# A change to a kernel

A Trainium2 kernel in Tile. Each change is traced through the code before it is run; then its result is given, and at the end why.

## The inputs

From the reference program:

~~~python
D_MODEL = 1024
BATCH = 1
SEQ = 256
DEPTH = 1
LRU_WIDTH = 512
LRU_BLOCKS = 8
LRU_BD = LRU_WIDTH // LRU_BLOCKS
LRU_C = 8.0
CONV_W = 4
DIFF_HEADS = 4
DIFF_HD = 64
DIFF_QBLK = 128
SWA_HEADS = 8
SWA_KV_HEADS = 2
SWA_GROUP = SWA_HEADS // SWA_KV_HEADS
SWA_HD = 64
WINDOW = 128
SWA_BLK = WINDOW
N_BRANCHES = 3
BRANCH_WIDTH = 512
REL_BUCKETS = 32
REL_MAX_DIST = 128
N_ATTN_HEADS = DIFF_HEADS + SWA_HEADS
N_EXPERTS = 32
TOP_K = 4
D_FF = 1024
SWIGLU_LIMIT = 7.0
SWIGLU_ALPHA = 1.702
MOE_BLK = 128
NORM_EPS = 1e-6
NEG_INF = -1e30
IN_SPLITS = (LRU_WIDTH, LRU_WIDTH,
             DIFF_HEADS * 2 * DIFF_HD, DIFF_HEADS * 2 * DIFF_HD, DIFF_HEADS * 2 * DIFF_HD,
             SWA_HEADS * SWA_HD, SWA_KV_HEADS * SWA_HD, SWA_KV_HEADS * SWA_HD,
             N_BRANCHES * D_MODEL)
IN_WIDTH = sum(IN_SPLITS)
MEM_LEN = 256
SSM_WIDTH = 512
SSM_GROUP = 16
SSM_GROUPS = SSM_WIDTH // SSM_GROUP
SSM_STATE = 64
DSA_HEADS = 8
DSA_HEAD_DIM = 64
IDX_HEADS = 4
IDX_DIM = 64
def setup_inputs(seed=0):
    out = dict(first_inputs(seed))
    for name, value in second_inputs(seed + 1).items():
        if name != "x":
            out[name + "_2"] = value
    return out
def setup_inputs(seed=0):
    import zlib
    import numpy as np
    out = dict(_drawn_inputs(seed))
    spreads = {}
    factors = {'norm_mix': 3.009,
     'lru_ba': 8.0,
     'lru_bx': 8.0,
     'diff_qnorm': 3.5,
     'diff_knorm': 8.0,
     'diff_subln': 3.221,
     'swa_qnorm': 6.079,
     'swa_knorm': 4.982,
     'swa_sinks': 5.72,
     'b1': 4.225,
     'b2': 5.015,
     'g_mem_2': 8.0,
     'lam_re_2': 200.0,
     'c_re_2': 175.616,
     'g_q_2': 30.292,
     'g_k_2': 28.281,
     'g_qm_2': 8.0,
     'g_km_2': 8.0,
     'b_expert_2': 34.092,
     'lam_im_2': 64.0,
     'log_dt_2': 64.0,
     'b_re_2': 64.0,
     'b_im_2': 64.0,
     'c_im_2': 64.0,
     'w_glu_2': 4.536,
     'g_ffn_2': 6.79,
     'b_group_2': 8.0}
    for name, (base, spread) in spreads.items():
        noise = np.random.default_rng([zlib.crc32(name.encode()), seed]).standard_normal(out[name].shape)
        drawn = base * np.exp(spread * noise) if base else spread * noise
        out[name] = jnp.asarray(drawn.astype(out[name].dtype))
    for name, factor in factors.items():
        out[name] = (out[name] * factor).astype(out[name].dtype)
    return out
~~~

## The kernel

This version passes the check below. Parts that the changes do not touch are left out, as marked.

~~~python
import math
from contextlib import ExitStack
import numpy as np
import concourse.bass as bass
import concourse.tile as tile
from concourse import mybir
from concourse._compat import with_exitstack
F32 = mybir.dt.float32
F32R = mybir.dt.float32r
BF = mybir.dt.bfloat16
I32 = mybir.dt.int32
AF = mybir.ActivationFunctionType
OP = mybir.AluOpType
AX = mybir.AxisListType
ET = mybir.EngineType
PSUM = bass.MemoryType.PSUM
# ... lines 17 to 21 left out
RMAGIC = 12582912.0
# ... lines 23 to 30 left out
def shape_constants():
    i = np.arange(128)
    inv = (1.0 / (np.float32(10000.0) ** (np.arange(0, 64, 2, dtype=np.float32) / np.float32(64)))).astype(np.float32)
    sel4 = np.zeros((128, 4))
    for j in range(4):
        sel4[32 * j, j] = 1
    parts = {
        "ident": np.eye(128), "anti": np.eye(128)[::-1], "strict": i[:, None] < i[None, :],
        "iota256": np.broadcast_to(np.arange(256), (128, 256)), "inv": np.broadcast_to(inv, (128, 32)), "sel4": sel4,
        "stack32": i[:, None] % 32 == np.arange(32)[None, :],
    }
    u = np.arange(383)
    d = 255 - u
    dd = np.clip(d, 0, 255)
    ratio = np.log(np.maximum(dd, 1).astype(np.float32) / np.float32(16)) / np.float32(math.log(128 / 16))
    large = 16 + (ratio * np.float32(16)).astype(np.int32)
    bucket = np.where(dd < 16, dd, np.minimum(large, 31))
    hot = np.zeros((33, 2, 383))
    for w, ok in enumerate((d >= 0, (d >= 0) & (d < 128))):
        hot[bucket[ok], w, u[ok]] = 1
        hot[32, w, ~ok] = 1
    return {k: np.asarray(v, np.float32) for k, v in parts.items()}, hot.reshape(33, 766).astype(np.float32)
def as_columns(v):
    return np.ascontiguousarray(np.asarray(v).reshape(-1, 128).T)
def twice(v):
    return np.tile(np.asarray(v).reshape(-1, 1), (2, 1))
def on_all(v):
    v = np.asarray(v).reshape(1, -1)
    return np.broadcast_to(v, (128, v.shape[1]))
def lay_out(g):
    consts, hot = shape_constants()
    first = {"c": as_columns(g["c"]), "norm_mix": as_columns(g["norm_mix"]), "b_ada": as_columns(g["b_ada"]),
             **{n: v for n, v in consts.items() if n != "anti"}}
    def blocks(w):
        m = np.zeros((128, 4, 128), np.float32)
# ... lines 66 to 68 left out
        return m.reshape(128, 512)
    second = {n: as_columns(g[n]) for n in ("norm_ffn", "conv_b", "conv_w", "lru_ba", "lru_bx", "lru_lambda", "diff_subln")}
# ... lines 71 to 78 left out
    e = np.arange(32)
# ... lines 80 to 83 left out
        for i, s0, m in group:
            places[i] = s0 + m
    for i, n in enumerate(places):
        rank[i] = next(order[n])
    route["key_row"], route["rank"], route["places"] = on_all(np.float32(key)), on_all(np.float32(rank)), on_all(np.float32(places))
# ... lines 89 to 95 stand in the diff
    ssm["g_km_2"] = as_columns(g["g_km_2"])
    ssm["g_q_2"] = on_all(g["g_q_2"])
    ssm["g_k_2"] = on_all(g["g_k_2"])
    route2 = {"g_ffn_2": as_columns(g["g_ffn_2"])}
    route2["b_route"] = np.concatenate([on_all(g["b_group_2"]), on_all(g["b_expert_2"])], 1)
    route2["w_route"] = np.concatenate([np.asarray(g["w_group_2"][0]), np.asarray(g["w_expert_2"][0])], 1).reshape(8, 128, 36).transpose(1, 0, 2).reshape(128, 288)
    for n in ("b_re_2", "b_im_2", "c_re_2", "c_im_2"):
        w = np.asarray(g[n][0])
        w = (w if n[0] == "b" else w.transpose(0, 2, 1)).reshape(4, 4, 2, 64, 16)
# ... lines 105 to 111 stand in the diff
    arrays = {n: np.concatenate(list(p.values()), 1) for n, p in packs.items()}
    spans = {}
    for n, p in packs.items():
        o = 0
        for k, v in p.items():
# ... lines 117 to 121 left out
def two_block_kernel(ctx: ExitStack, tc: tile.TileContext, A, spans, out, stop=None, dbg=None, only=None):
    nc = tc.nc
    PE, V, S, G = nc.tensor, nc.vector, nc.scalar, nc.gpsimd
# ... lines 125 to 136 left out
    def chunk(parts):
        i = next((i for i, r in enumerate(rings) if r[2] < r[1]), None)
# ... lines 139 to 168 left out
    packs = {}
    def load_pack(pool, name, eng):
        packs[name] = pool.tile(list(A[name].shape), F32, name=name)
# ... lines 172 to 175 left out
    def CW(name):
        pack, o, m = spans[name]
        return packs[pack][:, o:o + m]
    load_pack(const, "first", nc.sync)
    ident = CW("ident")
# ... lines 181 to 188 left out
        for _ in range(3):
# ... lines 190 to 198 left out
        V.tensor_scalar(n, n, RMAGIC, None, op0=OP.subtract)
# ... lines 200 to 211 left out
        V.scalar_tensor_tensor(y, q, 1.0, s, op0=OP.add, op1=OP.mult)
    def split(hi, lo, x, eng=None, scale=1.0, src=None):
        act(hi, x, AF.Copy, scale=scale)
        if isinstance(scale, float) and scale == 1.0:
            (eng or V).tensor_tensor(lo, x, hi.bitcast(F32), OP.subtract)
        else:
            V.scalar_tensor_tensor(lo, x, scale, hi.bitcast(F32), op0=OP.mult, op1=OP.subtract)
    class Weights:
# ... lines 220 to 228 left out
        def more(self, eng=G):
# ... lines 230 to 237 left out
        def product(self, ps, lhs, nk, done):
            hi, lo = lhs
            p = {}
            for h in range(0, nk, 4):
                for t in range(2):
                    for kk in range(4):
                        whi, wlo = self.ready[0 if t else kk]
                        k, tk = h + kk, slice(128 * t, 128 * t + 128)
# ... lines 246 to 256 left out
    class Lanes:
# ... lines 258 to 263 left out
        def quick(self, name, st):
            self.add(-1, name, st)
# ... lines 266 to 305 left out
            p = psp.tile([128, 2, 2, 128], F32, tag="tp", name="tp")
# ... lines 307 to 313 left out
            p = ps.tile([128, 512], F32, tag="tp", name="prow")
# ... lines 315 to 319 left out
    def mixer1(cx):
        ps = cx.enter_context(tc.tile_pool(name="psA", bufs=2, space=PSUM))
# ... lines 322 to 328 left out
        pa = main.enter_context(tc.tile_pool(name="pa1", bufs=1, side="right"))
# ... lines 330 to 349 left out
        with tc.tile_pool(name="t0", bufs=1, side="right") as t0:
# ... lines 351 to 364 left out
                pb = ps.tile([8, 383], F32, tag="tp", name="pb")
# ... lines 366 to 383 left out
            pc = ps.tile([128, 16], F32, tag="tp", name="pc")
# ... lines 385 to 396 left out
        pa = main.enter_context(tc.tile_pool(name="pa2", bufs=1, side="right"))
        sm = main.enter_context(tc.tile_pool(name="smA", bufs=2, side="right"))
# ... lines 399 to 408 left out
        def pair(name, tag):
# ... lines 410 to 412 left out
        lanes = Lanes(6)
# ... lines 414 to 427 left out
                p = ps.tile([128, 256], F32, tag="tp", name="pada")
# ... lines 429 to 434 left out
                p = ps.tile([128, 2], F32, tag="tp", name="pg2")
# ... lines 436 to 496 left out
            p = ps.tile([128, 4, 128], F32, tag="tp", name="tpq")
# ... lines 498 to 501 left out
        def on_tm(name, t, p):
# ... lines 503 to 524 left out
            elif name == "gr":
                q = sm.tile([128, 512], F32, tag="hq", name="hq")
                raw = sm.tile([128, 512], F32, tag="hsq", name="hsq", bufs=1)
# ... lines 528 to 534 left out
        def diff_stream(hp, b):
            yield from lanes.until("dq", "dk", "small")
            W = 128 * (b + 1)
            sc = [ps.tile([128, 2, 256], F32, tag="sc", name="sc") for _ in range(2)]
# ... lines 539 to 558 left out
            pt = ps.tile([128, 2, 2, 128], F32, tag="tp", name="tpa")
# ... lines 560 to 570 left out
            on = sm.tile([128, 256], F32, tag="on", name="on")
# ... lines 572 to 574 left out
            pt = ps.tile([128, 2, 128], F32, tag="tp", name="tpo")
# ... lines 576 to 578 left out
        def swa_stream(gp, b):
            yield from lanes.until("sq", "skv")
            W = 128 * (b + 1)
            sc = [ps.tile([128, 2, 256], F32, tag="sc", name="sc") for _ in range(2)]
# ... lines 583 to 611 left out
                pt = ps.tile([128, 2, 2, 128], F32, tag="tp", name="tpa")
# ... lines 613 to 627 left out
        def lru_stream():
# ... lines 629 to 631 left out
            cw = CW("conv_w")
# ... lines 633 to 641 left out
                p = ps.tile([128, 2, 256], F32, tag="sc", name="sc")
# ... lines 643 to 758 left out
    class Route:
# ... lines 760 to 769 left out
            self.one = pr.tile([128, 128], BF, name="one")
# ... lines 771 to 775 left out
        def turn(self, dc):
            for k2 in range(2 * dc, 2 * dc + 2):
                p = self.ps.tile([128, 2, 2, 128], F32, tag="tp", name="tp")
# ... lines 779 to 784 left out
                self.pl = self.ps.tile([128, 256], F32, tag="sc", name="pl")
# ... lines 786 to 791 left out
        def logits(self, lg, const):
# ... lines 793 to 796 left out
            m, same = (128, CW("stack32")) if n == 32 else (n, ident[0:n, 0:n])
            ls = self.pr.tile([m, 256], F32, name="rls")
            act(ls, self.pl[0:m, :], AF.Copy)
            p = self.ps.tile([128, 2, n], F32, tag="sc", name="pl2")
# ... lines 801 to 818 left out
            p = self.ps.tile([128, 2, 32], F32, tag="tp", name=tag + "pp")
# ... lines 820 to 822 left out
            pn = self.ps.tile([128, 32], F32, tag="tp", name=tag + "pn")
# ... lines 824 to 841 left out
        V.tensor_scalar(start, start, RMAGIC, None, op0=OP.add)
        V.tensor_scalar(start, start, RMAGIC, None, op0=OP.subtract)
        V.tensor_tensor_scan(end, ones.to_broadcast([128, 32]), start, 0.0, op0=OP.mult, op1=OP.add)
# ... lines 845 to 847 left out
    def static_phase(cx, name, hb, tri, wt, pos, items, groups, loads, n_up, w2_rows, up_part, bias, glu, up_shape, t_bufs, ahead, block, between=None, beside=None, finale=None, pos0=None):
# ... lines 849 to 852 left out
        iota = CW("iota256")
        def bank(tag):
            return psm.tile([128, 512], F32, tag=tag, name="p" + tag, bufs=t_bufs if tag == "t" else 1)
# ... lines 856 to 878 left out
        def turn(g, m, x, tag):
# ... lines 880 to 897 left out
        def collect(ys, p0, py, m):
            dw = 8 * m
            for d in range(128 // m):
                o_, i_ = ys[p0:p0 + m, dw * d:dw * d + dw], py[m * d:m * d + m, 0:dw]
# ... lines 902 to 909 left out
        def overflow():
# ... lines 911 to 923 left out
            with tc.For_i(0, count, 1):
# ... lines 925 to 948 left out
                py = bank("t")
# ... lines 950 to 969 left out
        for e in range(32):
# ... lines 971 to 977 left out
            for gi, p0, s0, m in segs[e]:
                if gi != gnow:
                    gnow, rows_ = gi, sum(x[2] for x in groups[gi])
# ... lines 981 to 1017 left out
            py = bank("t")
# ... lines 1019 to 1039 left out
    def setup_experts1():
# ... lines 1041 to 1046 left out
        pr = E1["route"].enter_context(tc.tile_pool(name="pr", bufs=1, side="right"))
# ... lines 1048 to 1052 left out
        E1.update(pm=pm, pr=pr, xT=xT, b1f=b1f, b1p=b1p, b2s=b2s)
# ... lines 1054 to 1079 left out
        p = ps.tile([128, 32], F32, tag="tp", name="pcr")
# ... lines 1081 to 1085 left out
    def finish_route1(ps, route):
# ... lines 1087 to 1100 left out
        pc = ps.tile([32, 1], F32, tag="tp", name="pcnt")
# ... lines 1102 to 1112 left out
        pi = ps.tile([128, 2, 32], F32, tag="tp", name="pids")
# ... lines 1114 to 1123 left out
        nm = pr.tile([128, 2], F32)
# ... lines 1125 to 1134 left out
        for _ in parts:
            pass
        pT = ps.tile([32, 2, 128], F32, tag="tp", name="pwt")
# ... lines 1138 to 1141 left out
        pp = ps.tile([32, 2, 128], F32, tag="tp", name="ppt")
# ... lines 1143 to 1146 left out
        po = ps.tile([128, 2, 2, 32], F32, tag="tp", name="porder")
# ... lines 1148 to 1154 left out
        E1.update(pos0=pos, pos=pos1, items=items, ids=id_int, b1sel=b1sel, e_col=e_col, wt=w1t, wtT=wtT, hb=route.parts, tri=route.tri)
# ... lines 1156 to 1159 left out
    def experts1(cx):
# ... lines 1161 to 1224 left out
        def finale(bank, mt):
# ... lines 1226 to 1228 left out
            for j in range(2):
                p = bank("u")
                for k in range(4):
                    PE.matmul(p[:, 128 * k:128 * k + 128], mc[:, 40 + 4 * j + k:41 + 4 * j + k].to_broadcast([128, 128]),
                              ident, start=True, stop=True)
                act(gf[:, 512 * j:512 * j + 512], p, AF.Copy)
# ... lines 1235 to 1247 left out
    def reduce_angle(n, r, ang):
        V.tensor_scalar(n, ang, 1.0 / TWO_PI, RMAGIC, op0=OP.mult, op1=OP.add)
        V.tensor_scalar(n, n, RMAGIC, None, op0=OP.subtract)
# ... lines 1251 to 1253 left out
    def sin_cos(sn, cs, r, half=3.1415925, scale=1.0):
        V.tensor_scalar(r, r, -half, half, op0=OP.max, op1=OP.min)
        act(sn, r, AF.Sin, scale=scale)
        act(cs, r, AF.Sin, scale=0.5 * scale)
        act(cs, cs, AF.Square)
        act(cs, cs, AF.Copy, scale=-2.0, bias=1.0)
    M2 = {}
    class Carve:
        def __init__(self, ap):
            self.ap, self.o = ap, 0
        def tile(self, shape, dt=F32, tag=None, name=None):
            n = int(np.prod(shape[1:]))
            v = self.ap[:, self.o:self.o + n]
            self.o += n
            if dt != F32:
                v = v.bitcast(dt)
            if len(shape) == 3:
                v = v.rearrange("p (a b) -> p a b", a=shape[1])
            return v
    def prepare2(bank):
        M2["stack"] = new_stack()
        pp = M2["stack"].enter_context(tc.tile_pool(name="pp", bufs=1))
        kmT = pp.tile([128, 4, 256], F32)
        vm = pp.tile([128, 2, 512], F32)
        rt = pp.tile([128, 3, 2, 2, 64], F32)
        cmax = pp.tile([128, 2, 256], F32)
        decay = pp.tile([128, 16], F32)
# ... lines 1281 to 1295 stand in the diff
        base = A["positions_2"]
        G.dma_start(pcol, base.rearrange("o (t p) -> p (o t)", p=128))
        prow = c1.tile([128, 256], I32)
        G.dma_start(prow, bass.AP(tensor=base.tensor, offset=base.offset, ap=[[0, 128], [1, 256]]))
        yield "vector"
        ms = c1.tile([128, 2])
        rs = c1.tile([128, 2])
        for t in range(2):
            act(mT[:, 4 * t:4 * t + 4, :].rearrange("p k d -> p (k d)"), memx[:, t, :], AF.Square, accum_out=ms[:, t:t + 1])
        rsqrt(c1, rs, ms, 1.0 / 1024, "nm")
        yield "vector"
        for t in range(2):
            V.tensor_scalar(memx[:, t, :], memx[:, t, :], rs[:, t:t + 1], None, op0=OP.mult)
        yield
        for k2 in range(4):
            p = bank("ut"[k2 % 2]).rearrange("p (k t n) -> p k t n", k=2, t=2)
            for kk in range(2):
                for t in range(2):
                    PE.transpose(p[:, kk, t, :], memx[:, t, 128 * (2 * k2 + kk):128 * (2 * k2 + kk) + 128], ident)
            for kk in range(2):
                k = 2 * k2 + kk
                V.tensor_scalar(mT[:, k, :], p[:, kk].rearrange("p a b -> p (a b)"), CW("g_mem_2")[:, k:k + 1], None, op0=OP.mult)
            if k2 % 2:
                yield
        for c in range(4):
            w = load_cols(A["w_mem_kv_2"][0], 256 * c, 256)
            p = bank("u").rearrange("p (t n) -> p t n", t=2)
            for t in range(2):
                for k in range(8):
                    PE.matmul(p[:, t, :], mT[:, k, 128 * t:128 * t + 128], w[:, k, :], start=(k == 0), stop=(k == 7))
            if c >= 2:
                act(vm[:, :, 256 * (c - 2):256 * (c - 2) + 256], p, AF.Copy)
            else:
                sq, q = memx[:, 0, 0:512], memx[:, 0, 512:1024]
                act(sq, p.rearrange("p t n -> p (t n)"), AF.Square)
                ms, rs = c1.tile([128, 4]), c1.tile([128, 4])
                V.tensor_reduce(ms, sq.rearrange("p (h d) -> p h d", d=128), AX.X, OP.add)
                rsqrt(c1, rs, ms, 1.0 / 128, "hr")
                V.tensor_tensor(q.rearrange("p (h d) -> p h d", d=128), p.rearrange("p t (h d) -> p (t h) d", d=128),
                                rs.unsqueeze(2).to_broadcast([128, 4, 128]), OP.mult)
                yield
                pt = bank("t")
                for i in range(4):
                    PE.transpose(pt[:, 128 * i:128 * i + 128], q[:, 128 * i:128 * i + 128], ident)
                for t in range(2):
                    act(kmT[:, 2 * c:2 * c + 2, 128 * t:128 * t + 128], pt[:, 256 * t:256 * t + 256].rearrange("p (h n) -> p h n", h=2),
                        AF.Copy, scale=CW("g_km_2"))
            yield "vector" if c == 3 else None
        c1 = Carve(memx[:, 1, :])
        halves = []
        for src, n in ((prow, 256), (pcol, 2)):
            for op, v in ((OP.arith_shift_right, 16), (OP.bitwise_and, 65535)):
                hf = c1.tile([128, n])
# ... lines 1349 to 1352 left out
        d1 = memx[:, 0, 0:256]
        d2 = memx[:, 0, 256:512]
        for t in range(2):
            V.tensor_scalar(d1, halves[0], halves[2][:, t:t + 1], 65536.0, op0=OP.subtract, op1=OP.mult)
            V.tensor_scalar(d2, halves[1], halves[3][:, t:t + 1], None, op0=OP.subtract)
            V.tensor_tensor(d1, d1, d2, OP.add)
            V.tensor_scalar(d1, d1, 0.0, 2.0, op0=OP.is_le, op1=OP.mult)
            V.tensor_scalar(cmax[:, t, :], d1, -1.0, 3e38, op0=OP.add, op1=OP.mult)
            yield "vector"
        posf = c1.tile([128, 2])
        V.tensor_copy(posf, pcol)
        ang, n_, sn, cs = (c1.tile([128, 2, 32]) for _ in range(4))
# ... lines 1365 to 1368 left out
        sin_cos(sn, cs, ang)
        yield "vector"
        for h in range(2):
            V.tensor_copy(rt[:, 0, :, 0, 32 * h:32 * h + 32], cs)
            V.tensor_scalar(rt[:, 0, :, 1, 32 * h:32 * h + 32], sn, 2.0 * h - 1.0, None, op0=OP.mult)
        for i, gn_ in ((1, "g_q_2"), (2, "g_k_2")):
            g_ = CW(gn_)
            for t in range(2):
                V.tensor_tensor(rt[:, i, t, 0, :], rt[:, 0, t, 0, :], g_, OP.mult)
                for h in range(2):
# ... lines 1379 to 1385 stand in the diff
        yield "vector"
        lr, li = CW("lam_re_2"), CW("lam_im_2")
        V.tensor_tensor(xr_, lr, dt, OP.mult)
        V.tensor_tensor(thr, li, dt, OP.mult)
        expm1_small(c1, q_, s2, xr_, "xr")
        yield "vector"
        V.scalar_tensor_tensor(decay, q_, 1.0, s2, op0=OP.add, op1=OP.mult)
        V.tensor_tensor(em1, q_, s2, OP.mult)
        V.tensor_scalar(s2, s2, -1.0, None, op0=OP.add)
        V.tensor_tensor(em1, em1, s2, OP.add)
# ... lines 1396 to 1398 left out
        V.tensor_scalar(turn_hi, thr, 32768.0 / TWO_PI, RMAGIC, op0=OP.mult, op1=OP.add)
        V.tensor_scalar(turn_hi, turn_hi, RMAGIC, 1.0 / 32768, op0=OP.subtract, op1=OP.mult)
        V.scalar_tensor_tensor(turn_lo, turn_hi, -PI_1, thr, op0=OP.mult, op1=OP.add)
        V.scalar_tensor_tensor(turn_lo, turn_hi, -PI_2, turn_lo, op0=OP.mult, op1=OP.add)
        V.tensor_scalar(turn_lo, turn_lo, 1.0 / TWO_PI, None, op0=OP.mult)
        V.tensor_tensor(turn, turn_hi, turn_lo, OP.add)
        act(sn2, thr, AF.Sin)
        yield "vector"
        act(cm, thr, AF.Sin, scale=0.5)
        V.tensor_tensor(cm, cm, cm, OP.mult)
        V.tensor_scalar(cm, cm, -2.0, None, op0=OP.mult)
        V.tensor_tensor(nre, em1, cm, OP.mult)
        V.tensor_tensor(nre, nre, em1, OP.add)
        V.tensor_tensor(nre, nre, cm, OP.add)
        V.tensor_tensor(nim, decay, sn2, OP.mult)
        V.tensor_tensor(den, lr, lr, OP.mult)
        V.tensor_tensor(em1, li, li, OP.mult)
        V.tensor_tensor(den, den, em1, OP.add)
        V.reciprocal(den, den)
        yield "vector"
        V.tensor_tensor(cre, nre, lr, OP.mult)
        V.tensor_tensor(em1, nim, li, OP.mult)
        V.tensor_tensor(cre, cre, em1, OP.add)
        V.tensor_tensor(cre, cre, den, OP.mult)
        V.tensor_tensor(cim, nim, lr, OP.mult)
        V.tensor_tensor(em1, nre, li, OP.mult)
# ... lines 1425 to 1450 stand in the diff
        if "stack" not in M2:
# ... lines 1452 to 1458 stand in the diff
        load_pack(pa, "third", S)
        hT = [pa.tile([128, 8, 256], F32R, name=f"hU{i}") for i in range(2)]
        gqm = pa.tile([128, 1], F32)
# ... lines 1462 to 1469 stand in the diff
            act(sq[:, :n], p, AF.Square)
            ms = sm.tile([128, nh], F32, tag="hms", name="hms")
            V.tensor_reduce(ms, sq[:, :n].rearrange("p (h d) -> p h d", d=dh), AX.X, OP.add)
            rs = sm.tile([128, nh], F32, tag="hrs", name="hrs")
            rsqrt(sm, rs, ms, 1.0 / dh, "hr")
            V.tensor_tensor(q, p.rearrange("p (h d) -> p h d", d=dh), rs.unsqueeze(2).to_broadcast([128, nh, dh]), OP.mult)
        w_in = A["w_in_2"][0]
        names = ("ssm", "dsa", "mem")
# ... lines 1478 to 1490 left out
        with tc.tile_pool(name="t1", bufs=1, side="right") as t1:
            x2 = dram.tile([128, 2, 1024], F32)
            G.dma_start(x2, xres)
            for part in range(4):
                W.more()
                transpose_feats(ps, xres, lambda k, i_: split(hT[0][:, k, :], hT[1][:, k, :], i_, scale=CW("g_mix_2")[:, k:k + 1]), (part,))
# ... lines 1497 to 1499 left out
            for t in range(2):
                act(square, xres[:, t, :], AF.Square, accum_out=ms[:, t:t + 1])
# ... lines 1502 to 1504 left out
        if stop == "pre2":
            dump(hT, kmT, vm, rt, cmax, decay, BT)
            return True
        pa = main.enter_context(tc.tile_pool(name="pc2", bufs=1, side="right"))
        sm = main.enter_context(tc.tile_pool(name="smC", bufs=2, side="right"))
        merged = xres
        kT = pa.tile([128, 1, 256], F32)
        qiT = pa.tile([128, 3, 256], F32)
# ... lines 1513 to 1520 stand in the diff
            o[name] = [pa.tile([128, 4, 256], F32R, tag=f"oo{i}", name=f"oo{i}", bufs=2) for i in range(2)]
        def rope(dst, src, nh, kind, t):
            cs_, sn_ = (rt[:, kind, t, i, :].unsqueeze(1).to_broadcast([128, nh, 64]) for i in range(2))
            y = hv(sm.tile([128, 512], F32, tag="hsq", name="ry", bufs=1))[:, :nh]
            for h in range(2):
                V.tensor_tensor(y[:, :, 32 * h:32 * h + 32], src[:, :, 32 - 32 * h:64 - 32 * h], sn_[:, :, 32 * h:32 * h + 32], OP.mult)
            V.tensor_tensor(dst, src, cs_, OP.mult)
            V.tensor_tensor(dst, dst, y, OP.add)
        def finish(q, nt, dst, gain, t):
            yield 2
            p = ps.tile([128, 4, 128], F32, tag="tp", name="tpq")
# ... lines 1532 to 1537 stand in the diff
            q = sm.tile([128, 512], F32, tag="hq", name="hq")
            if name == "idx":
                scale = rs[:, t:t + 1]
                act(q[:, 0:320], p[:, 128:448], AF.Copy, scale=scale)
                act(q[:, 384:448], p[:, 0:64], AF.Copy, scale=scale)
                act(vd[:, t, :], p[:, 64:128], AF.Copy, scale=scale)
                act(wis[:, t, :], p[:, 448:452], AF.Copy, scale=rs_idx[:, t:t + 1])
                rope(hv(q[:, 0:320]), hv(q[:, 0:320]), 5, 0, t)
                V.tensor_copy(q[:, 320:384], q[:, 256:320])
                lanes.quick("t:idx", finish(q, 3, qiT, 1.0, t))
                head_norm(q[:, 384:448], 1, 64, hv(q[:, 384:448]))
                rope(hv(q[:, 384:448]), hv(q[:, 384:448]), 1, 2, t)
                V.tensor_copy(q[:, 448:512], q[:, 384:448])
                lanes.quick("t:idx", finish(q[:, 384:512], 1, kT, 1.0, t))
# ... lines 1552 to 1558 stand in the diff
            if name == "q":
                head_norm(q, 8, 64, hv(q))
                rope(hv(q), hv(q), 8, 1, t)
                lanes.quick("t:q", finish(q, 4, heads_T[name], 0.125, t))
            else:
                head_norm(q, 4, 128, q.rearrange("p (h d) -> p h d", d=128))
                lanes.quick("t:qm", finish(q, 4, heads_T[name], gqm, t))
        def index_stream(t):
            yield from lanes.until("t:idx")
            sc = [ps.tile([128, 2, 256], F32, tag="sc", name="sc") for _ in range(2)]
            for i in range(2):
                for j in range(2):
                    PE.matmul(sc[j][:, i, :], qiT[64 * j:64 * j + 64, i, 128 * t:128 * t + 128], qiT[64 * j:64 * j + 64, 2, :],
                              start=True, stop=True)
            s_ = sm.tile([128, 2, 2, 256], F32, tag="s", name="s")
            for j in range(2):
                act(s_[:, j], sc[j], AF.Relu)
# ... lines 1576 to 1579 left out
            V.tensor_tensor(x, x, cmax[:, t, :], OP.min)
# ... lines 1581 to 1588 left out
            V.tensor_tensor(x, x, cmax[:, t, :], OP.min)
# ... lines 1590 to 1599 left out
        def turn(s_):
            out_ = []
            for a in range(2):
                pt = ps.tile([128, 2, 2, 128], F32, tag="tp", name="tpa")
                for j in range(2):
                    for kt in range(2):
                        PE.transpose(pt[:, j, kt, :], s_[:, j, a, 128 * kt:128 * kt + 128], ident)
                aT = sm.tile([128, 2, 2, 128], F32, tag="aT", name="aT", bufs=4)
                act(aT, pt, AF.Copy)
                out_.append(aT)
            return out_
        def dsa_stream(ip, t):
            yield from lanes.until("t:q")
            sc = [ps.tile([128, 2, 256], F32, tag="sc", name="sc") for _ in range(2)]
            for a in range(2):
                for j in range(2):
                    PE.matmul(sc[j][:, a, :], heads_T["q"][64 * j:64 * j + 64, 2 * ip + a, 128 * t:128 * t + 128], kT[64 * j:64 * j + 64, 0, :],
# ... lines 1617 to 1619 left out
            for j in range(2):
                V.tensor_tensor(s_[:, j], sc[j], selm[:, t, :].unsqueeze(1).to_broadcast([128, 2, 256]), OP.add)
# ... lines 1622 to 1624 left out
            aTs = turn(s_)
# ... lines 1626 to 1631 left out
            split(*(x[:, 2 * ip:2 * ip + 2, 128 * t:128 * t + 128] for x in o["dsa"]), po)
            yield
        def mem_stream(t):
            yield from lanes.until("t:qm")
            sc = [ps.tile([128, 2, 256], F32, tag="sc", name="sc") for _ in range(2)]
            s_ = sm.tile([128, 2, 2, 256], F32, tag="s", name="s")
            mx = sm.tile([128, 2, 2], F32, tag="mx", name="mx")
            for j in range(2):
                for a in range(2):
                    PE.matmul(sc[j][:, a, :], heads_T["qm"][:, 2 * a + j, 128 * t:128 * t + 128], kmT[:, 2 * a + j, :], start=True, stop=True)
                V.tensor_reduce(mx[:, j, :], sc[j], AX.X, OP.max, negate=True)
            soft((sc, s_), mx)
            lanes.left["qm"] -= 1
            yield 3
            aTs = turn(s_)
            yield
            po = ps.tile([128, 4, 128], F32, tag="o", name="po", bufs=1)
            for a in range(2):
                for j in range(2):
                    for kt in range(2):
                        PE.matmul(po[:, 2 * a + j, :], vm[:, kt, 128 * (2 * a + j):128 * (2 * a + j) + 128], aTs[a][:, j, kt, :],
                                  start=(kt == 0), stop=(kt == 1))
            split(*(x[:, :, 128 * t:128 * t + 128] for x in o["mem"]), po)
# ... lines 1655 to 1714 stand in the diff
            tg[n, dc] = pa.tile([128, 2, 512], F32, tag="tg", name="tg", bufs=2)
            return W.product(pj, hT, 8, lambda t, p: act(tg[n, dc][:, t, :], p, AF.Tanh, scale=rs_half[:, t:t + 1]))
        def branch(n, dc, first):
            def done(t, p):
                g, mv = tg[n, dc][:, t, :], merged[:, t, 512 * dc:512 * dc + 512]
# ... lines 1720 to 1725 left out
        def main3():
            first = True
            for what, *at in PLAN2:
                if what == "gate":
                    yield from gate(*at)
                elif what == "up":
# ... lines 1732 to 1735 left out
                    for dc in range(2):
                        for i, _ in enumerate(branch(n, dc, first)):
# ... lines 1738 to 1741 left out
                else:
# ... lines 1743 to 1746 left out
                    if name == "u":
                        lanes.add(3, "ssm", *(ssm_stream(ut) for ut in range(4)), glu_stream())
                        lanes.add(0, "idx", *(index_stream(t) for t in range(2)))
                    elif name == "qm":
                        pair("mem")
                        lanes.left["qm"] = 2
                        lanes.add(2, "mem", *(mem_stream(t) for t in range(2)))
                    elif name == "q":
                        pair("dsa")
                        lanes.add(0, "dsa", *(dsa_stream(ip, t) for t in range(2) for ip in range(2)))
        T = {}
        def start_tail():
            M2.pop("stack").close()
            T["stack"] = new_stack()
            tl = T["stack"].enter_context(tc.tile_pool(name="tailC", bufs=1))
            blocks = [column_blocks(A["w_out_2"][0], 512 * dc, 512) for dc in range(2)]
            used_up()
            T["w"] = W.after = Weights(tl, 5, [lambda dc=dc: blocks[dc] for dc in range(2)])
            T["m"] = [tl.tile([128, 8, 256], F32R, name=f"mT{i}") for i in range(2)]
            T["x"] = tl.tile([128, 2, 1024], F32, name="xin")
            G.dma_start(T["x"], x2)
# ... lines 1768 to 1799 left out
    def setup_experts2():
        E2["stack"], E2["route"] = new_stack(), new_stack()
        pm = E2["stack"].enter_context(tc.tile_pool(name="pn", bufs=1, side="right"))
        pr = E2["route"].enter_context(tc.tile_pool(name="pq", bufs=1, side="right"))
# ... lines 1804 to 1807 left out
        E2.update(pm=pm, pr=pr, gbc=gbc)
    def start_route2(ps):
        return Route(ps, E2["pm"], E2["pr"], CW("w_route").rearrange("p (k e) -> p k e", k=8), 36, CW("g_ffn_2"), E2["gbc"], E2["pr"].tile([128, 8, 256], F32, name="xT"))
    def finish_route2(ps, route):
# ... lines 1812 to 1831 left out
        nm = pr.tile([128, 2, 2], F32)
# ... lines 1833 to 1846 left out
        V.scalar_tensor_tensor(sw, sw, 0.5, gate, op0=OP.mult, op1=OP.mult)
        V.tensor_tensor(wt, wt, sw.unsqueeze(2).to_broadcast([128, 2, 32]), OP.mult)
        for _ in parts:
            pass
        E2.update(pos=pos, items=items, wt=wt, hb=route.parts, tri=route.tri)
    def experts2(cx):
        if not E2:
# ... lines 1854 to 1856 left out
            with tc.tile_pool(name="psS", bufs=2, space=PSUM) as ps:
# ... lines 1858 to 1897 left out
        if only and part.__name__ not in only:
# ... lines 1899 to 1907 left out
def kernel(**inputs):
# ... lines 1909 to 1912 left out
    packs, spans = packed(inputs)
# ... lines 1914 to 1923 left out
~~~

## The check

Each version is built for the chip and then run in the instruction-level simulator with its race detector on. The run must end, and the outputs must be finite and agree with the reference within bounds. A version can fail by a data race, a semaphore race, a deadlock, NaN or inf, wrong values, a read of memory that it has not written, or a refusal by the build. The simulator fills memory that was never written with NaN and refuses most reads of bytes that still belong to an earlier tile. Tile gives a tile its slot at its first write; tiles of one tag take their slots in the order in which the code first writes them, while other ready work may be reordered; a deadlock over slots is found when the kernel is built.

## Change 1, to the kernel above

~~~diff
--- before.py
+++ after.py
@@ -89,7 +89,7 @@
     route["key_col"] = np.tile(np.float32(key).reshape(32, 1), (4, 1))
     route["e_col"] = np.float32(np.arange(128).reshape(128, 1) % 32)
     route["w_router"] = np.asarray(g["w_router"][0]).reshape(8, 128, 32).transpose(1, 0, 2).reshape(128, 256)
-    third = {n: as_columns(g[n]) for n in ("g_mix_2", "d_skip_2")}
+    third = {n: as_columns(g[n]) for n in ("g_mix_2",)}
     ssm = {n: as_columns(g[n]) for n in ("g_mem_2", "lam_re_2", "lam_im_2")}
     ssm["log_dt_2"] = as_columns(np.repeat(np.asarray(g["log_dt_2"]).reshape(-1), 64))
     third["g_qm_2"] = as_columns(g["g_qm_2"])
@@ -105,7 +105,8 @@
         m = np.zeros((2, 64, 4, 4, 2, 16), np.float32)
         for q in range(2):
             m[q, :, :, :, q] = w[:, :, q].transpose(2, 0, 1, 3)
-        (ssm if n[0] == "b" else third)[n] = m.reshape(128, 512)
+        ssm[n] = m.reshape(128, 512)
+    ssm["d_pair_2"] = np.broadcast_to(np.asarray(g["d_skip_2"]).reshape(8, 2, 1, 32), (8, 2, 2, 32)).reshape(8, 128).T
     return {"first": first, "second": second, "route": route, "third": third, "ssm": ssm, "route2": route2}, hot
 def packed(g):
     packs, hot = lay_out(g)
@@ -1281,15 +1282,17 @@
         turn = pp.tile([128, 16], F32)
         turn_hi = pp.tile([128, 16], F32)
         turn_lo = pp.tile([128, 16], F32)
-        BT = pp.tile([128, 4, 2, 128], F32)
-        tab = pp.tile([128, 16, 2, 256], F32)
-        M2.update(kmT=kmT, vm=vm, rt=rt, cmax=cmax, decay=decay, BT=BT, tab=tab)
-        raw = tab.rearrange("p a b c -> p (a b c)")
-        memx = raw[:, 0:2048].rearrange("p (t d) -> p t d", t=2)
-        mT = raw[:, 2048:4096].rearrange("p (k d) -> p k d", k=8)
+        raw = pp.tile([128, 8192], F32, name="ssm_raw")
+        tab = raw[:, 0:4096].rearrange("p (a b c) -> p a b c", a=16, b=2)
+        BT = raw[:, 4096:6144].rearrange("p (a b c) -> p a b c", a=8, b=2)
+        CP = raw[:, 6144:8192].rearrange("p (b a t c) -> p b a t c", b=2, a=16, t=2)
+        KT = pp.tile([128, 8, 64], F32)
+        M2.update(kmT=kmT, vm=vm, rt=rt, cmax=cmax, decay=decay, BT=BT, tab=tab, CP=CP, KT=KT)
+        memx = raw[:, 4096:6144].rearrange("p (t d) -> p t d", t=2)
+        mT = raw[:, 6144:8192].rearrange("p (k d) -> p k d", k=8)
         n_ssm = A["ssm"].shape[1]
-        packs["ssm"] = raw[:, 4096:4096 + n_ssm]
-        c1 = Carve(raw[:, 4096 + n_ssm:8192])
+        packs["ssm"] = raw[:, 4096 - n_ssm:4096]
+        c1 = Carve(raw[:, 0:4096 - n_ssm])
         G.dma_start(memx, A["mem_2"].rearrange("o (t p) d -> p (o t) d", p=128))
         G.dma_start(packs["ssm"], A["ssm"])
         pcol = c1.tile([128, 2], I32)
@@ -1379,7 +1382,7 @@
                     V.tensor_tensor(rt[:, i, t, 1, 32 * h:32 * h + 32], rt[:, 0, t, 1, 32 * h:32 * h + 32],
                                     g_[:, 32 - 32 * h:64 - 32 * h], OP.mult)
             yield "vector"
-        c1 = Carve(raw[:, 0:4096])
+        c1 = Carve(raw[:, 0:4096 - n_ssm])
         v16 = lambda: c1.tile([128, 16])
         dt, xr_, thr, q_, s2, em1, sn2, cm, nre, nim, den, cre, cim = (v16() for _ in range(13))
         exp_small(c1, dt, CW("log_dt_2"), "dt")
@@ -1425,26 +1428,76 @@
         V.tensor_tensor(cim, cim, em1, OP.subtract)
         V.tensor_tensor(cim, cim, den, OP.mult)
         yield
-        bre = CW("b_re_2").rearrange("p (s c) -> p s c", c=32)
-        bim = CW("b_im_2").rearrange("p (s c) -> p s c", c=32)
-        crb = cre.unsqueeze(2).to_broadcast([128, 16, 32])
-        cib = cim.unsqueeze(2).to_broadcast([128, 16, 32])
-        m1, m2 = c1.tile([128, 16, 32]), c1.tile([128, 16, 32])
+        l1r, l1i, l2r, l2i, dre, dim = (v16() for _ in range(6))
+        V.tensor_scalar(cm, cm, 1.0, None, op0=OP.add)
+        V.tensor_tensor(l1r, decay, cm, OP.mult)
+        V.tensor_tensor(l1i, decay, sn2, OP.mult)
+        def times(zr, zi, ar, ai, br, bi):
+            V.tensor_tensor(zr, ar, br, OP.mult)
+            V.tensor_tensor(em1, ai, bi, OP.mult)
+            V.tensor_tensor(zr, zr, em1, OP.subtract)
+            V.tensor_tensor(zi, ar, bi, OP.mult)
+            V.tensor_tensor(em1, ai, br, OP.mult)
+            V.tensor_tensor(zi, zi, em1, OP.add)
+        times(l2r, l2i, l1r, l1i, l1r, l1i)
+        times(dre, dim, cre, cim, l1r, l1i)
+        V.tensor_tensor(decay, decay, decay, OP.mult)
+        for x in (turn, turn_hi, turn_lo):
+            V.tensor_scalar(x, x, 2.0, None, op0=OP.mult)
+        yield "vector"
+        bre, bim, cre_, cng_ = (CW(n).rearrange("p (s c) -> p s c", c=32) for n in ("b_re_2", "b_im_2", "c_re_2", "c_im_2"))
+        V.tensor_scalar(cng_, cng_, -1.0, None, op0=OP.mult)
+        def wide(x):
+            return x.unsqueeze(2).to_broadcast([128, 16, 32])
+        PB = CP
+        m2 = c1.tile([128, 16, 32])
         for c, (p1, p2, op) in enumerate(((bre, bim, OP.subtract), (bim, bre, OP.add))):
-            V.tensor_tensor(m1, p1, crb, OP.mult)
-            V.tensor_tensor(m2, p2, cib, OP.mult)
-            V.tensor_tensor(m1, m1, m2, op)
-            p = bank("u").rearrange("p (u n) -> p u n", u=4)
-            for ut in range(4):
-                PE.transpose(p[:, ut, :], m1[:, 4 * ut:4 * ut + 4, :].rearrange("p a b -> p (a b)"), ident)
-            V.tensor_copy(BT[:, :, c, :], p)
-            yield "vector" if c else None
+            for tk, (fr, fi) in enumerate(((dre, dim), (cre, cim))):
+                m1 = PB[:, c, :, tk, :]
+                V.tensor_tensor(m1, p1, wide(fr), OP.mult)
+                V.tensor_tensor(m2, p2, wide(fi), OP.mult)
+                V.tensor_tensor(m1, m1, m2, op)
+            yield "vector"
+        for c in range(2):
+            for h in range(2):
+                p = bank("u").rearrange("p (u n) -> p u n", u=4)
+                for i in range(4):
+                    PE.transpose(p[:, i, :], PB[:, c, 8 * h + 2 * i:8 * h + 2 * i + 2, :, :].rearrange("p a t c -> p (a t c)"), ident)
+                V.tensor_copy(BT[:, 4 * h:4 * h + 4, c, :], p)
+                yield
+        p = bank("u").rearrange("p (u n) -> p u n", u=8)
+        for s in range(16):
+            pair, q = divmod(s, 2)
+            for t_in in range(2):
+                for t_out in range(t_in, 2):
+                    for c, cw in enumerate((cre_, cng_)):
+                        PE.matmul(p[64 * q + 32 * t_in:64 * q + 32 * t_in + 32, pair, 32 * t_out:32 * t_out + 32],
+                                  PB[:, c, s, 1 - (t_out - t_in), :], cw[:, s, :], start=(c == 0), stop=(c == 1))
+        V.memset(KT, 0.0)
+        for q in range(2):
+            for t_in in range(2):
+                rows_ = slice(64 * q + 32 * t_in, 64 * q + 32 * t_in + 32)
+                V.tensor_copy(KT[rows_, :, 32 * t_in:64], p[rows_, :, 32 * t_in:64])
+        same = c1.tile([128, 64])
+        V.tensor_tensor(same, ident[:, 0:64], ident[:, 64:128], OP.add)
+        yield "vector"
+        for pair in range(8):
+            V.scalar_tensor_tensor(KT[:, pair, :], same, CW("d_pair_2")[:, pair:pair + 1], KT[:, pair, :], op0=OP.mult, op1=OP.add)
+        yield "vector"
+        for tk, (fr, fi) in enumerate(((l1r, l1i), (l2r, l2i))):
+            for c, (p1, p2, op) in enumerate(((cre_, cng_, OP.add), (cng_, cre_, OP.subtract))):
+                m1 = CP[:, c, :, tk, :]
+                V.tensor_tensor(m1, p1, wide(fr), OP.mult)
+                V.tensor_tensor(m2, p2, wide(fi), OP.mult)
+                V.tensor_tensor(m1, m1, m2, op)
+            yield "vector"
+        iota = CW("iota256")[:, 0:128]
         for s in range(16):
             sn, cs = tab[:, s, 0, :], tab[:, s, 1, :]
-            V.tensor_scalar(sn, CW("iota256"), turn[:, s:s + 1], RMAGIC, op0=OP.mult, op1=OP.add)
+            V.tensor_scalar(sn, iota, turn[:, s:s + 1], RMAGIC, op0=OP.mult, op1=OP.add)
             V.tensor_scalar(sn, sn, RMAGIC, None, op0=OP.subtract)
-            V.scalar_tensor_tensor(cs, CW("iota256"), turn_hi[:, s:s + 1], sn, op0=OP.mult, op1=OP.subtract)
-            V.scalar_tensor_tensor(cs, CW("iota256"), turn_lo[:, s:s + 1], cs, op0=OP.mult, op1=OP.add)
+            V.scalar_tensor_tensor(cs, iota, turn_hi[:, s:s + 1], sn, op0=OP.mult, op1=OP.subtract)
+            V.scalar_tensor_tensor(cs, iota, turn_lo[:, s:s + 1], cs, op0=OP.mult, op1=OP.add)
             sin_cos(sn, cs, cs, 0.4999999, TWO_PI)
             yield "vector"
     def mixer2(cx):
@@ -1452,7 +1505,7 @@
             with tc.tile_pool(name="psp", bufs=1, space=PSUM) as psp:
                 for _ in prepare2(lambda tag: psp.tile([128, 512], F32, tag=tag, name=tag)):
                     pass
-        kmT, vm, rt, cmax, decay, BT, tab = (M2[n] for n in ("kmT", "vm", "rt", "cmax", "decay", "BT", "tab"))
+        kmT, vm, rt, cmax, decay, BT, tab, CP, KT = (M2[n] for n in ("kmT", "vm", "rt", "cmax", "decay", "BT", "tab", "CP", "KT"))
         ps = cx.enter_context(tc.tile_pool(name="psC", bufs=2, space=PSUM))
         main = new_stack()
         pa = main.enter_context(tc.tile_pool(name="pc1", bufs=1, side="right"))
@@ -1462,8 +1515,6 @@
         gq4 = pa.tile([128, 1], F32)
         V.memset(gq4, 0.25)
         V.tensor_scalar(gqm, CW("g_qm_2"), 128.0 ** -0.5, None, op0=OP.mult)
-        cneg = CW("c_im_2")
-        V.tensor_scalar(cneg, cneg, -1.0, None, op0=OP.mult)
         def head_norm(p, nh, dh, q):
             n = nh * dh
             sq = sm.tile([128, 512], F32, tag="hsq", name="hsq", bufs=1)
@@ -1513,8 +1564,9 @@
         vd = pa.tile([128, 2, 64], F32)
         wis = pa.tile([128, 2, 4], F32)
         selm = pa.tile([128, 2, 256], F32)
-        uT = pa.tile([128, 4, 256], F32)
-        wglu = tab[:, 0:4].rearrange("p a b c -> p a (b c)")
+        uS = pa.tile([128, 8, 128], F32)
+        yT = pa.tile([128, 4, 256], F32)
+        wglu = tab[:, 0:8].rearrange("p (k a) b c -> p k (a b c)", k=4)
         o, heads_T = {}, {}
         lanes = Lanes(5)
         def pair(name):
@@ -1532,6 +1584,16 @@
             for i in range(nt):
                 PE.transpose(p[:, i, :], q[:, 128 * i:128 * i + 128], ident)
             act(dst[:, :, 128 * t:128 * t + 128], p[:, :nt, :], AF.Copy, scale=gain)
+        def finish_u(q, t):
+            yield 2
+            p = ps.tile([128, 4, 128], F32, tag="tp", name="tpu")
+            for i in range(4):
+                PE.transpose(p[:, i, :], q[:, 128 * i:128 * i + 128], ident)
+            for i in range(4):
+                for tk in range(2):
+                    r = 64 * (i % 2) + 32 * tk
+                    act(uS[r:r + 32, :, 64 * t:64 * t + 64].rearrange("p (u h) c -> p h u c", h=2)[:, i // 2],
+                        p[32 * i:32 * i + 32].rearrange("p u (c a) -> p a u c", a=2)[:, tk], AF.Copy)
         def hv(ap):
             return ap.rearrange("p (h d) -> p h d", d=64)
         def on_tm(name, t, p):
@@ -1552,7 +1614,7 @@
                 return
             act(q, p, AF.Copy, scale=rs[:, t:t + 1])
             if name == "u":
-                lanes.quick("t:u", finish(q, 4, uT, 1.0, t))
+                lanes.quick("t:u", finish_u(q, t))
                 return
             if t == 0:
                 heads_T[name] = pa.tile([128, 4, 256], F32, tag="heads", name="heads")
@@ -1655,60 +1717,73 @@
             yield
         def ssm_stream(ut):
             yield from lanes.until("t:u")
-            py = ps.tile([128, 256], F32, tag="py", name="py", bufs=1)
-            for i in range(4):
-                s = 4 * ut + i
-                sn, cs = (tab[:, s, j, :].unsqueeze(1).to_broadcast([128, 2, 256]) for j in range(2))
-                bu = ps.tile([128, 2, 256], F32, tag="sc", name="bu")
-                for c in range(2):
-                    PE.matmul(bu[:, c, :], BT[32 * i:32 * i + 32, ut, c, :], uT[32 * i:32 * i + 32, ut, :], start=True, stop=True)
-                m1 = sm.tile([128, 2, 256], F32, tag="m1", name="m1")
-                m2 = sm.tile([128, 2, 256], F32, tag="m2", name="m2")
+            py = ps.tile([128, 2, 128], F32, tag="py", name="py", bufs=1)
+            for q in range(2):
+                tiles = slice(4 * ut + q, 4 * ut + q + 3, 2)
+                sn, cs = (tab[:, tiles, j, :].unsqueeze(2).to_broadcast([128, 2, 2, 128]) for j in range(2))
+                bu = ps.tile([128, 2, 2, 128], F32, tag="sc", name="bu")
+                half = slice(64 * q, 64 * q + 64)
+                for h in range(2):
+                    for c in range(2):
+                        PE.matmul(bu[:, h, c, :], BT[half, 2 * ut + h, c, :], uS[half, 2 * ut + h, :], start=True, stop=True)
+                m1 = sm.tile([128, 2, 2, 128], F32, tag="m1", name="m1")
+                m2 = sm.tile([128, 2, 2, 128], F32, tag="m2", name="m2")
                 V.tensor_tensor(m1, bu, cs, OP.mult)
                 V.tensor_tensor(m2, bu, sn, OP.mult)
-                V.tensor_tensor(m1[:, 0], m1[:, 0], m2[:, 1], OP.add)
-                V.tensor_tensor(m1[:, 1], m1[:, 1], m2[:, 0], OP.subtract)
-                z = sm.tile([128, 2, 256], F32, tag="z", name="z")
-                for c in range(2):
-                    V.tensor_tensor_scan(z[:, c], decay[:, s:s + 1].to_broadcast([128, 256]), m1[:, c], 0.0, op0=OP.mult, op1=OP.add)
-                V.tensor_tensor(m1, z, cs, OP.mult)
-                V.tensor_tensor(m2, z, sn, OP.mult)
-                V.tensor_tensor(z[:, 0], m1[:, 0], m2[:, 1], OP.subtract)
-                V.tensor_tensor(z[:, 1], m1[:, 1], m2[:, 0], OP.add)
+                V.tensor_tensor(m1[:, :, 0], m1[:, :, 0], m2[:, :, 1], OP.add)
+                V.tensor_tensor(m1[:, :, 1], m1[:, :, 1], m2[:, :, 0], OP.subtract)
+                z = sm.tile([128, 2, 2, 129], F32, tag="z", name="z")
+                V.memset(z[:, :, :, 0:1], 0.0)
+                zs = z[:, :, :, 1:129]
+                for h in range(2):
+                    for c in range(2):
+                        s = 4 * ut + 2 * h + q
+                        V.tensor_tensor_scan(zs[:, h, c], decay[:, s:s + 1].to_broadcast([128, 128]), m1[:, h, c], 0.0, op0=OP.mult, op1=OP.add)
                 yield
-                def project(s=s, i=i, z=z):
-                    for c, nm in enumerate(("c_re_2", "c_im_2")):
-                        PE.matmul(py[32 * i:32 * i + 32, :], CW(nm)[:, 32 * s:32 * s + 32], z[:, c], start=(c == 0), stop=(c == 1))
-                if i:
+                V.tensor_tensor(m1, zs, cs, OP.mult)
+                V.tensor_tensor(m2, zs, sn, OP.mult)
+                V.tensor_tensor(zs[:, :, 0], m1[:, :, 0], m2[:, :, 1], OP.subtract)
+                V.tensor_tensor(zs[:, :, 1], m1[:, :, 1], m2[:, :, 0], OP.add)
+                yield
+                def project(q=q, half=half, z=z):
+                    for h in range(2):
+                        PE.matmul(py[half, h, :], KT[half, 2 * ut + h, :], uS[half, 2 * ut + h, :], start=True, stop=False)
+                        for c in range(2):
+                            PE.matmul(py[half, h, :], CP[:, c, 4 * ut + 2 * h + q].rearrange("p t c -> p (t c)"), z[:, h, c, 0:128], start=False, stop=(c == 1))
+                if q:
                     late()
                 late = project
                 yield
             yield
             late()
-            y = uT[:, ut, :]
-            V.scalar_tensor_tensor(y, y, CW("d_skip_2")[:, ut:ut + 1], py, op0=OP.mult, op1=OP.add)
             g = sm.tile([128, 512], F32, tag="hsq", name="sa", bufs=1)[:, 0:256]
-            V.tensor_tensor(g, y, y, OP.mult)
+            y = py.rearrange("p a b -> p (a b)")
+            act(g, y, AF.Square)
             V.tensor_scalar(g, g, 0.044715, 1.0, op0=OP.mult, op1=OP.add)
             V.tensor_tensor(g, g, y, OP.mult)
             act(g, g, AF.Tanh, scale=math.sqrt(2.0 / math.pi))
-            V.scalar_tensor_tensor(y, g, 1.0, y, op0=OP.add, op1=OP.mult)
+            V.scalar_tensor_tensor(uS[:, 2 * ut:2 * ut + 2, :].rearrange("p a b -> p (a b)"), g, 1.0, y, op0=OP.add, op1=OP.mult)
             if ut == 1:
                 S.dma_start(wglu, A["w_glu_2"][0].rearrange("(k p) f -> p k f", p=128))
         def glu_stream():
             tt = [sm.tile([128, 2, 256], F32, tag="m1", name="gt") for i in range(2)]
+            for i in range(4):
+                for tk in range(2):
+                    r = 64 * (i % 2) + 32 * tk
+                    act(yT[32 * i:32 * i + 32, :, 128 * tk:128 * tk + 128],
+                        uS[r:r + 32].rearrange("p (u h) c -> p h u c", h=2)[:, i // 2], AF.Copy)
             yield 8
             for i in range(4):
                 p = ps.tile([128, 2, 256], F32, tag="sc", name="pgl")[:, 0]
                 for k in range(4):
-                    PE.matmul(p, wglu[:, k, 128 * i:128 * i + 128], uT[:, k, :], start=(k == 0), stop=(k == 3))
+                    PE.matmul(p, wglu[:, k, 128 * i:128 * i + 128], yT[:, k, :], start=(k == 0), stop=(k == 3))
                 act(tt[i // 2][:, i % 2], p, AF.Tanh, scale=0.25)
                 yield 4
             pair("ssm")
             for i in range(4):
                 g = tt[i // 2][:, i % 2]
-                V.scalar_tensor_tensor(g, g, 1.0, uT[:, i, :], op0=OP.add, op1=OP.mult)
-                split(*(x[:, i, :] for x in o["ssm"]), g, scale=gq4)
+                V.scalar_tensor_tensor(g, g, 1.0, yT[:, i, :], op0=OP.add, op1=OP.mult)
+                split(*(x[:, i, :].rearrange("p (c a) -> p c a", a=2) for x in o["ssm"]), g.rearrange("p (a c) -> p c a", a=2), scale=gq4)
         tg = {}
         pj = pj_tiles(ps, 2)
         def gate(n, dc):
~~~

### Trace

1. The hunks, in order.
- `lay_out`: `d_skip_2` leaves "third"; `c_re_2`, `c_im_2` and a new `d_pair_2` [128, 8] join "ssm".
- `prepare2` tiles: one `raw` [128, 8192] holds `tab` (0:4096), `BT`/`memx` (4096:6144), `CP`/`mT` (6144:8192); the pack ends at 4096; new `KT` [128, 8, 64].
- The last `Carve` shrinks to `0:4096 - n_ssm`.
- New λ, λ², `PB`, `CP`, and `BT`, `KT` through `bank("u")`; `tab` rows become 128 long.
- `mixer2`: `cneg` removed; `uS`, `yT` replace `uT`; `wglu` is `tab[:, 0:8]`; new `finish_u`.
- `ssm_stream`: token pairs, new `bu`, `z`, `py`, `project`; `glu_stream` fills `yT`.

2. Does the scratch fit? `n_ssm` = 8 + 16·3 + 1 + 64 + 64 + 4·512 + 8 = 2241 from the printed entries. The pack occupies columns 1855:4096 and `c1` has 1855. First carve: 2 + 256 + 4 + 16 plus `rsqrt` scratch. Last carve: 19·16 + 512 + 64 = 880 plus small helper tiles; the helpers' lines are left out. The margin is about 970 columns before the helper tiles. New SBUF: `KT` 2 KiB and `yT` 4 KiB, less the old `BT` 4 KiB, a net 2 KiB; the total cannot be formed.

3. Aliases inside `raw`. `BT` overwrites `memx`, whose last users (`halves`, `d1`, `posf`, `sn`, `cs`) finish in the rope tables earlier. `PB` overwrites `mT`, last read by the `w_mem_kv_2` matmuls. `tab` overwrites `c1` and the pack only in the last loop, after `CP` has consumed `cre_`, `cng_`, `l1r`, `l2r`; that loop reads `iota`, `turn`, `turn_hi`, `turn_lo`, all outside `raw`. The final `CP` writes follow the transposes and `KT` matmuls that read `PB`. All are one tile, whose access history orders them. `mixer2` reads `g_qm_2` and `g_mix_2`, still in "third". `wglu` covers tiles 0..7, last read by `ut` = 1 (tiles 4..7), and its DMA is issued after that; shape [128, 4, 512].

4. The algebra. With x_{2c+1} = λ²x_{2c-1} + λβu_{2c} + βu_{2c+1}: `PB` tk=0 takes `dre, dim` (λβ) and tk=1 takes β. `decay` is squared and `turn` doubled after `l1r`, `l1i` are formed; `cm + 1` is cos θ. The index `1 - (t_out - t_in)` gives β on the diagonal and λβ for t_in=0, t_out=1. For `CP`, c=0 is cre·fr + cng·fi = Re(Cλ), and c=1 is cng·fr − cre·fi = −Im(Cλ), with λ for tk=0 and λ² for tk=1. `z[:, h, c, 0:128]` is the state shifted by one pair, column 0 set by `V.memset`. Is the doubled angle still exact? `turn_hi` is a multiple of 2/32768 and `iota` stops at 127, so products span the same range as before. The recurrence agrees.

5. The layouts. Tile s = 4u + i has pair 2u + i//2 and half i%2. `finish_u` writes rows `64 * (i % 2) + 32 * tk`, pair `(u h)` with h = i//2, from `p[32 * i:32 * i + 32]` token parity tk: for i=3, tk=1, rows 96:128, pairs 1, 3, 5, 7. The two values of t cover columns 0:128, so all of `uS` is written. `BT` pair 4h + i holds tiles 8h + 2i and +1 as rows (a t c), matching. `tiles` gives 4ut + q and 4ut + q + 2, equal to `s`. `d_pair_2[64q + 32t + c, pair]` is channel 64·pair + 32q + c = 32s + c. `same[p, j]` is 1 at j = p mod 64. `yT` column 128tk + c maps to token 2c + tk in `split`. Every index agrees.

6. The `KT` build in PSUM. Each two-matmul group closes before the next opens, and `start` clears bits, not data, so finished blocks survive. Operands span all 128 partitions; outputs start at 0, 32, 64, 96. The unwritten block (t_in=1, t_out=0) is skipped by `32 * t_in:64`, and `V.memset(KT, 0.0)` supplies its zeros. The `scalar_tensor_tensor` has every operand at partition 0.

7. `bu`. For fixed q all four matmuls use rows `half`, one row tile, into one 2 KiB bank. The next q takes a fresh "sc" tile, read by VectorE before reuse. No two row tiles meet here.

8. `py` is 1 KiB, one bank. Do the accumulation bits hold? q=0, h=0: the `KT` matmul with `start=True` clears quadrants 0–1 and writes columns 0:128; two `CP` matmuls add. h=1 clears again after h=0 has closed. q=1 uses quadrants 2–3. The flags are consistent.

9. Do row tiles meet in that bank? Line one, `PE.matmul(py[half, h, :], KT[half, 2 * ut + h, :], uS[half, ...], start=True, stop=False)`, contracts over 64 partitions: rows 0–63 for q=0, rows 64–127 for q=1. The next instruction on TensorE, `PE.matmul(py[half, h, :], CP[:, c, ...], z[:, h, c, 0:128], ...)`, contracts over 128 rows into the same bytes. After it the h=1 `KT` matmul returns to 64 rows in the same bank and quadrants. The removed `project` wrote `py` only with 128-row matmuls, so this mixing is new.

10. What orders them? Tile gives two TensorE instructions queue order only, enough except across row tiles; `project` uses one PSUM tile. The Trainium skill, "PSUM — Partial Sum Buffer", says different row tiles cannot use one bank at once and software must synchronise them; its measured collision is for row tiles of one tiling mode in one bank and quadrant. For q=1 the pair is a tile at row 64 against a tile at row 0. The 64-row tile overlaps the rows of the 128-row tile, and whether that overlap serialises the two, the Trainium skill does not say. Between q=0 and q=1 the last write is the 128-row `CP` matmul on quadrants 0–1, followed by the row-64 `KT` matmul on quadrants 2–3 of the same bank. No printed line puts a wait between any of these. The suspicion stays open, first at ut=0.

11. Remaining places. Reading `py`: `act(g, y, AF.Square)` on ScalarE, then VectorE reads, chained through `g`; each VectorE instruction has one PSUM input. `z` has `bufs=2` with two tiles per `ut`, the first released by `late()`. `tt` takes both "m1" slots as before. `glu_stream` reads `uS` after the four streams in lane 3; the `Lanes` lines are left out. In `finish_u` every access starts at a multiple of 32 partitions.

12. Weighing. Layout, algebra, aliasing and accumulation bits close on printed lines. The one open finding is steps 9–10: matmuls of different row tiles write one `py` bank with queue order alone, on every schedule. The forecast is a PSUM bank conflict reported as a data race; a pass is the main alternative if overlapping row tiles count as ordered.

Verdict before the run: it fails with a data race (chance of passing: 42 in 100).

### Result

The version passed the check. It also gave the right result on a Trainium2 chip.

## Why change 1 passed

A near version failed with a data race:

~~~text
PsumBankConflict: PSUM bank conflict (core 0): PE WRITE(bu_10606) and the earlier PE WRITE(bu_10606) both use PSUM bank 4, partitions 0-31, and nothing orders them: the earlier instruction is PE instruction #8062 and engine PE is only synchronized with PE instructions through #8052. PSUM collision: two Tensor Engine matmuls from different row tiles (stationary operands at SBUF partitions 0 and 64, tiling mode 64x128) write the same PSUM bank quadrant (partitions 0-127 and 0-127) without ordering. The PE array runs different row tiles of one tiling mode concurrently; on trn2 this is NRT error 1004 (PSUM_COLLISION) at 4 or more fp32 columns per matmul and silently wrong sums at 1-2 columns.
[cut]
~~~

From that version to this one (the hunks that bear on the fault; 2 others are left out):

~~~diff
--- before.py
+++ after.py
@@ -1719,11 +1719,12 @@
             yield from lanes.until("t:u")
             py = ps.tile([128, 2, 128], F32, tag="py", name="py", bufs=1)
-            for h in range(2):
-                pair = 2 * ut + h
-                sn, cs = (tab[:, 2 * pair:2 * pair + 2, j, :].unsqueeze(2).to_broadcast([128, 2, 2, 128]) for j in range(2))
+            for q in range(2):
+                tiles = slice(4 * ut + q, 4 * ut + q + 3, 2)
+                sn, cs = (tab[:, tiles, j, :].unsqueeze(2).to_broadcast([128, 2, 2, 128]) for j in range(2))
                 bu = ps.tile([128, 2, 2, 128], F32, tag="sc", name="bu")
-                for q in range(2):
+                half = slice(64 * q, 64 * q + 64)
+                for h in range(2):
                     for c in range(2):
-                        PE.matmul(bu[:, q, c, :], BT[64 * q:64 * q + 64, pair, c, :], uS[64 * q:64 * q + 64, pair, :], start=True, stop=True)
+                        PE.matmul(bu[:, h, c, :], BT[half, 2 * ut + h, c, :], uS[half, 2 * ut + h, :], start=True, stop=True)
                 m1 = sm.tile([128, 2, 2, 128], F32, tag="m1", name="m1")
                 m2 = sm.tile([128, 2, 2, 128], F32, tag="m2", name="m2")
~~~

The exposed place is PSUM bank sharing among the new 64-row matmuls in `ssm_stream`. The rule stands in the message and in the Trainium skill, "PSUM — Partial Sum Buffer": unordered matmuls from different row tiles of one tiling mode collide when they write the same bank and the same 32-partition quadrant.

In the near version one `bu` tile held both halves: `PE.matmul(bu[:, q, c, :], BT[64 * q:64 * q + 64, pair, c, :], ...)` with `q` as the inner loop. That gives stationary operands at partitions 0 and 64, each writing partitions 0-127 of one 2 KiB bank. The message names exactly this: `bu_10606`, bank 4, mode 64x128.

This version makes `q` the outer loop and allocates `bu` inside it. With `half = slice(64 * q, 64 * q + 64)` fixed, all four matmuls into a `bu` tile come from one row tile, and the other half gets another "sc" tile.

`py` stays one bank, but `py[half, h, :]` ties the output to the row tile: rows 0-63 write quadrants 0-1, rows 64-127 write quadrants 2-3. The `CP` matmuls that share those quadrants contract over 128 rows, another tiling mode. The check passed, and the separate chip run gave the right result.

The trace in hindsight. Step 10 went wrong and step 12 built the forecast on it. It cited the collision as one of "row tiles of one tiling mode in one bank and quadrant", then did not test both conditions on its pairs. "For q=1 the pair is a tile at row 64 against a tile at row 0" sets a 64-row `KT` matmul against a 128-row `CP` matmul: different tiling modes, assumed to count as two row tiles. The pair across q, placed by the step itself on quadrants 0-1 and 2-3, shares no quadrant. The only same-mode pair at different rows is `KT` at q=0 and q=1, and `py[half, h, :]` keeps those in disjoint quadrants. Listing mode, row start and quadrants for each matmul would have closed the suspicion. Step 7 had already closed the real risk at `bu`. The counts 2241, 1855 and 880 in step 2 hold. Its "net 2 KiB" is false: it leaves out the "third" pack, whose tile loses `c_re_2`, `c_im_2` and `d_skip_2` (512 + 512 + 4 = 1028 columns, about 4 KiB), so the printed tiles take about 2 KiB less per partition, not more.

To carry over. Where a change adds matmuls on 64-partition operand slices, list for each PSUM tile the tiling mode, row start and output quadrants of every writer. The collision stated by the message needs different row tiles of one mode in the same bank and quadrant, so give such writers separate tiles or disjoint quadrants.
